# Row pitch of the split activation buffers h_hi and h_lo and of the feed-forward output y_ffn in SBUF

A Trainium2 kernel in raw Bass, reviewed for correctness before it was run.

## The reference

~~~python
import math
import jax, jax.numpy as jnp
from jax import lax
import numpy as np
D_MODEL = 1024
BATCH = 1
SEQ = 512
DEPTH = 2
MEM_LEN = 256
Q_BLOCK = 128
NSA_Q_BLOCK = 32
N_BUCKETS = 32
MAX_DISTANCE = 128
RMS_EPS = 1e-6
ROPE_THETA = 10000.0
NEG_INF = -1e30
D_FF = 2816
A_HEADS = 8
A_KV = 2
A_GRP = A_HEADS // A_KV
A_DH = 64
CMP_LEN = 32
CMP_STRIDE = 16
SLC_LEN = 64
SLC_TOP = 16
WIN = 512
FORCE_BONUS = 1e3
B_HEADS = 8
B_DH = 64
IDX_HEADS = 8
IDX_DH = 32
IDX_TOPK_MAX = 256
C_HEADS = 8
C_Q_RANK = 256
C_KV_RANK = 128
C_DN = 64
C_DR = 32
C_DV = 64
D_HEADS = 4
D_DH = 64
D_DV = 128
X_HEADS = 4
X_DH = 128
N_BIAS_HEADS = A_HEADS + B_HEADS + D_HEADS
EV_SIZES = (A_HEADS * A_DH, 6 * A_KV * A_DH, 3 * A_HEADS,
            B_HEADS * B_DH, B_DH, B_DH, IDX_HEADS * IDX_DH, IDX_DH, IDX_HEADS)
EV_IN = sum(EV_SIZES)
EV_OUT = A_HEADS * A_DH + B_HEADS * B_DH
OD_SIZES = (C_Q_RANK, C_KV_RANK, C_DR, D_HEADS * 2 * D_DH, D_HEADS * 2 * D_DH, D_HEADS * D_DV)
OD_IN = sum(OD_SIZES)
OD_OUT = C_HEADS * C_DV + D_HEADS * D_DV
kernel_name = 'hybrid_nsa_dsa_mla_diff_macaron_block'
def rmsnorm(x, g):
    x32 = x.astype(jnp.float32)
    y = x32 * lax.rsqrt(jnp.mean(x32 * x32, axis=-1, keepdims=True) + RMS_EPS)
    return (y * g.astype(jnp.float32)).astype(x.dtype)
def swiglu(h, wg, wu, wd):
    return (jax.nn.silu(h @ wg) * (h @ wu)) @ wd
def split_cols(p, sizes):
    return jnp.split(p, [int(c) for c in np.cumsum(sizes)[:-1]], axis=-1)
def masked_softmax(logits, mask):
    p = jax.nn.softmax(jnp.where(mask, logits, NEG_INF), axis=-1)
    return p * mask
def rel_bucket(dist):
    max_exact = N_BUCKETS // 2
    d = jnp.maximum(dist, 0)
    log_ratio = jnp.log(jnp.maximum(d, 1).astype(jnp.float32) / max_exact) / math.log(MAX_DISTANCE / max_exact)
    large = jnp.minimum(max_exact + (log_ratio * (N_BUCKETS - max_exact)).astype(jnp.int32), N_BUCKETS - 1)
    return jnp.where(d < max_exact, d, large)
def rel_bias(dist, tab):
    b = tab.astype(jnp.float32)[rel_bucket(dist)]
    nh = tab.ndim - 1
    return jnp.moveaxis(b, tuple(range(dist.ndim, dist.ndim + nh)), tuple(range(nh)))
def rope(x):
    S = x.shape[1]
    half = x.shape[-1] // 2
    inv = ROPE_THETA ** (-jnp.arange(half, dtype=jnp.float32) / half)
    ang = jnp.arange(S, dtype=jnp.float32)[:, None] * inv[None, :]
    shape = (S,) + (1,) * (x.ndim - 3) + (half,)
    cos, sin = jnp.cos(ang).reshape(shape), jnp.sin(ang).reshape(shape)
    x1 = x[..., :half].astype(jnp.float32)
    x2 = x[..., half:].astype(jnp.float32)
    return jnp.concatenate([x1 * cos - x2 * sin, x1 * sin + x2 * cos], axis=-1).astype(x.dtype)
def blockwise(fn, blk, *q_side):
    B, S = q_side[0].shape[:2]
    n = S // blk
    xs = tuple(jnp.moveaxis(a.reshape((B, n, blk) + a.shape[2:]), 1, 0) for a in q_side)
    out = lax.map(lambda a: fn(a[0], *a[1:]), (jnp.arange(n, dtype=jnp.int32),) + xs)
    return jnp.moveaxis(out, 0, 1).reshape((B, S) + out.shape[3:])
def gather_rows(a, idx):
    return jax.vmap(lambda ai, ii: ai[ii])(a, idx)
def nsa_mixer(q, kv6, gate_logits, tab, cmp_pe, cmp_w):
    B, S = q.shape[:2]
    q = q.reshape(B, S, A_KV, A_GRP, A_DH)
    gate_logits = gate_logits.reshape(B, S, A_KV, A_GRP, 3)
    kv6 = kv6.reshape(B, S, 6, A_KV, A_DH)
    k_c, v_c, k_s, v_s, k_w, v_w = (kv6[:, :, i] for i in range(6))
    tab_g = tab.reshape(N_BUCKETS, A_KV, A_GRP)
    scale = A_DH ** -0.5
    n_cmp = (S - CMP_LEN) // CMP_STRIDE + 1
    cmp_start = jnp.arange(n_cmp) * CMP_STRIDE
    cmp_end = cmp_start + CMP_LEN - 1
    tok = cmp_start[:, None] + jnp.arange(CMP_LEN)[None, :]
    k_cmp = jnp.einsum('bnlgd,lde->bnge', k_c[:, tok] + cmp_pe[0][:, None, :], cmp_w[0])
    v_cmp = jnp.einsum('bnlgd,lde->bnge', v_c[:, tok] + cmp_pe[1][:, None, :], cmp_w[1])
    n_sb = S // SLC_LEN
    n_top = min(SLC_TOP, n_sb)
    sb_start = jnp.arange(n_sb) * SLC_LEN
    overlap = ((cmp_start[:, None] < sb_start[None, :] + SLC_LEN)
               & (cmp_end[:, None] >= sb_start[None, :])).astype(jnp.float32)
    k_sb = k_s.reshape(B, n_sb, SLC_LEN, A_KV, A_DH).transpose(0, 3, 1, 2, 4)
    v_sb = v_s.reshape(B, n_sb, SLC_LEN, A_KV, A_DH).transpose(0, 3, 1, 2, 4)
    k_wp = jnp.pad(k_w, ((0, 0), (WIN, 0), (0, 0), (0, 0)))
    v_wp = jnp.pad(v_w, ((0, 0), (WIN, 0), (0, 0), (0, 0)))
    blk_ids = jnp.arange(n_sb)
    g_ids = jnp.arange(A_KV)[:, None, None]
    def block(qi, qb, gb):
        T = qb.shape[1]
        t = qi * T + jnp.arange(T)
        s_c = (jnp.einsum('btgrd,bngd->bgrtn', qb, k_cmp).astype(jnp.float32) * scale
               + rel_bias(t[:, None] - cmp_end[None, :], tab_g))
        p_c = masked_softmax(s_c, cmp_end[None, :] <= t[:, None])
        o_c = jnp.einsum('bgrtn,bngd->btgrd', p_c.astype(v_cmp.dtype), v_cmp)
        imp = jnp.einsum('bgrtn,nj->bgtj', p_c, overlap)
        cur = (t // SLC_LEN)[:, None]
        forced = (blk_ids == 0) | (blk_ids == cur) | (blk_ids == cur - 1)
        score = jnp.where(blk_ids <= cur, imp + FORCE_BONUS * forced, NEG_INF)
        _, sel = lax.top_k(score, n_top)
        k_sel = jax.vmap(gather_rows)(k_sb, sel).reshape(B, A_KV, T, n_top * SLC_LEN, A_DH)
        v_sel = jax.vmap(gather_rows)(v_sb, sel).reshape(B, A_KV, T, n_top * SLC_LEN, A_DH)
        pos = (sel[..., None] * SLC_LEN + jnp.arange(SLC_LEN)).reshape(B, A_KV, T, n_top * SLC_LEN)
        dist = t[:, None] - pos
        bias_s = jnp.moveaxis(tab_g.astype(jnp.float32)[rel_bucket(dist), g_ids], -1, 2)
        s_s = jnp.einsum('btgrd,bgtkd->bgrtk', qb, k_sel).astype(jnp.float32) * scale + bias_s
        p_s = masked_softmax(s_s, (dist >= 0)[:, :, None])
        o_s = jnp.einsum('bgrtk,bgtkd->btgrd', p_s.astype(v_sel.dtype), v_sel)
        k_win = lax.dynamic_slice_in_dim(k_wp, qi * T, T + WIN, axis=1)
        v_win = lax.dynamic_slice_in_dim(v_wp, qi * T, T + WIN, axis=1)
        s_pos = qi * T - WIN + jnp.arange(T + WIN)
        dist_w = t[:, None] - s_pos[None, :]
        vis_w = (dist_w >= 0) & (dist_w < WIN) & (s_pos[None, :] >= 0)
        s_w = (jnp.einsum('btgrd,bsgd->bgrts', qb, k_win).astype(jnp.float32) * scale
               + rel_bias(dist_w, tab_g))
        p_w = masked_softmax(s_w, vis_w)
        o_w = jnp.einsum('bgrts,bsgd->btgrd', p_w.astype(v_win.dtype), v_win)
        g = jax.nn.sigmoid(gb.astype(jnp.float32))
        o = g[..., 0:1] * o_c + g[..., 1:2] * o_s + g[..., 2:3] * o_w
        return o.astype(qb.dtype)
    out = blockwise(block, NSA_Q_BLOCK, q, gate_logits)
    return out.reshape(B, S, A_HEADS * A_DH)
def dsa_mixer(q, k, v, iq, ik, iw, tab):
    B, S = q.shape[:2]
    k_top = min(IDX_TOPK_MAX, S // 4)
    q = q.reshape(B, S, B_HEADS, B_DH)
    iq = iq.reshape(B, S, IDX_HEADS, IDX_DH)
    scale = B_DH ** -0.5
    key_pos = jnp.arange(S)
    def block(qi, qb, iqb, iwb):
        T = qb.shape[1]
        t = qi * T + jnp.arange(T)
        idx_logit = jax.nn.relu(jnp.einsum('bthd,bsd->bths', iqb, ik).astype(jnp.float32))
        idx_score = jnp.einsum('bth,bths->bts', iwb.astype(jnp.float32), idx_logit)
        idx_score = jnp.where(key_pos[None, :] <= t[:, None], idx_score, NEG_INF)
        _, sel = lax.top_k(idx_score, k_top)
        k_sel = gather_rows(k, sel)
        v_sel = gather_rows(v, sel)
        dist = t[:, None] - sel
        s = (jnp.einsum('bthd,btkd->bhtk', qb, k_sel).astype(jnp.float32) * scale
             + jnp.moveaxis(tab.astype(jnp.float32)[rel_bucket(dist)], -1, 1))
        p = masked_softmax(s, (dist >= 0)[:, None])
        o = jnp.einsum('bhtk,btkd->bthd', p.astype(v_sel.dtype), v_sel)
        return o.reshape(B, T, B_HEADS * B_DH)
    return blockwise(block, Q_BLOCK, q, iq, iw)
def mla_mixer(c_q, c_kv, k_rope, q_norm, kv_norm, w_uq, w_ukv):
    B, S = c_q.shape[:2]
    q = (rmsnorm(c_q, q_norm) @ w_uq).reshape(B, S, C_HEADS, C_DN + C_DR)
    q_nope, q_rope = q[..., :C_DN], rope(q[..., C_DN:])
    kv = (rmsnorm(c_kv, kv_norm) @ w_ukv).reshape(B, S, C_HEADS, C_DN + C_DV)
    k_nope, v = kv[..., :C_DN], kv[..., C_DN:]
    k_r = rope(k_rope)
    scale = (C_DN + C_DR) ** -0.5
    key_pos = jnp.arange(S)
    def block(qi, qn, qr):
        T = qn.shape[1]
        t = qi * T + jnp.arange(T)
        s = (jnp.einsum('bthd,bshd->bhts', qn, k_nope)
             + jnp.einsum('bthd,bsd->bhts', qr, k_r)).astype(jnp.float32) * scale
        p = masked_softmax(s, key_pos[None, :] <= t[:, None])
        o = jnp.einsum('bhts,bshd->bthd', p.astype(v.dtype), v)
        return o.reshape(B, T, C_HEADS * C_DV)
    return blockwise(block, Q_BLOCK, q_nope, q_rope)
def diff_mixer(q, k, v, lam, subln, tab, lam_init):
    B, S = q.shape[:2]
    q = q.reshape(B, S, D_HEADS, 2, D_DH)
    k = k.reshape(B, S, D_HEADS, 2, D_DH)
    v = v.reshape(B, S, D_HEADS, D_DV)
    lam32 = lam.astype(jnp.float32)
    lam_full = jnp.exp(jnp.sum(lam32[0] * lam32[1])) - jnp.exp(jnp.sum(lam32[2] * lam32[3])) + lam_init
    scale = D_DH ** -0.5
    key_pos = jnp.arange(S)
    def block(qi, qb):
        T = qb.shape[1]
        t = qi * T + jnp.arange(T)
        dist = t[:, None] - key_pos[None, :]
        s = jnp.einsum('bthed,bshed->behts', qb, k).astype(jnp.float32) * scale + rel_bias(dist, tab)
        p = masked_softmax(s, dist >= 0)
        a = p[:, 0] - lam_full * p[:, 1]
        o = jnp.einsum('bhts,bshd->bthd', a.astype(v.dtype), v)
        o = rmsnorm(o, subln) * (1.0 - lam_init)
        return o.reshape(B, T, D_HEADS * D_DV)
    return blockwise(block, Q_BLOCK, q)
def mem_xattn(h, m, wq, wkv, wo):
    B, S = h.shape[:2]
    q = (h @ wq).reshape(B, S, X_HEADS, X_DH)
    kv = (m @ wkv).reshape(B, m.shape[1], 2, X_HEADS, X_DH)
    k, v = kv[:, :, 0], kv[:, :, 1]
    s = jnp.einsum('bshd,bmhd->bhsm', q, k).astype(jnp.float32) * X_DH ** -0.5
    p = jax.nn.softmax(s, axis=-1)
    o = jnp.einsum('bhsm,bmhd->bshd', p.astype(v.dtype), v)
    return o.reshape(B, S, X_HEADS * X_DH) @ wo
def even_mixer(h, w_in, w_out, cmp_pe, cmp_w, rel_tab):
    qa, kva, ga, qb, kb, vb, iq, ik, iw = split_cols(h @ w_in, EV_SIZES)
    o_a = nsa_mixer(qa, kva, ga, rel_tab[:, :A_HEADS], cmp_pe, cmp_w)
    o_b = dsa_mixer(qb, kb, vb, iq, ik, iw, rel_tab[:, A_HEADS:A_HEADS + B_HEADS])
    return jnp.concatenate([o_a, o_b], axis=-1) @ w_out
def odd_mixer(h, w_in, w_out, q_norm, kv_norm, w_uq, w_ukv, lam, subln, rel_tab, lam_init):
    c_q, c_kv, k_rope, qd, kd, vd = split_cols(h @ w_in, OD_SIZES)
    o_c = mla_mixer(c_q, c_kv, k_rope, q_norm, kv_norm, w_uq, w_ukv)
    o_d = diff_mixer(qd, kd, vd, lam, subln, rel_tab[:, A_HEADS + B_HEADS:], lam_init)
    return jnp.concatenate([o_c, o_d], axis=-1) @ w_out
def setup_inputs(seed: int = 0) -> dict:
    key = jax.random.key(seed)
    ks = jax.random.split(key, 24)
    n_even = (DEPTH + 1) // 2
    n_odd = DEPTH // 2
    f32 = jnp.float32
    def dense(k, shape, fan_in):
        return jax.random.normal(k, shape, f32) * fan_in ** -0.5
    def gain(k, shape):
        return 1.0 + 0.05 * jax.random.normal(k, shape, f32)
    return {
        'x': jax.random.normal(ks[0], (BATCH, SEQ, D_MODEL), f32),
        'mem': jax.random.normal(ks[1], (BATCH, MEM_LEN, D_MODEL), f32),
        'rel_bias_table': 0.2 * jax.random.normal(ks[2], (N_BUCKETS, N_BIAS_HEADS), f32),
        'norm_pre': gain(ks[3], (DEPTH, 4, D_MODEL)),
        'norm_post': gain(ks[4], (DEPTH, 4, D_MODEL)),
        'mem_norm': gain(ks[5], (DEPTH, D_MODEL)),
        'ffn_wg': dense(ks[6], (DEPTH, 2, D_MODEL, D_FF), D_MODEL),
        'ffn_wu': dense(ks[7], (DEPTH, 2, D_MODEL, D_FF), D_MODEL),
        'ffn_wd': dense(ks[8], (DEPTH, 2, D_FF, D_MODEL), D_FF),
        'ev_w_in': dense(ks[9], (n_even, D_MODEL, EV_IN), D_MODEL),
        'ev_cmp_pe': 0.5 * jax.random.normal(ks[10], (n_even, 2, CMP_LEN, A_DH), f32),
        'ev_cmp_w': dense(ks[11], (n_even, 2, CMP_LEN, A_DH, A_DH), CMP_LEN * A_DH),
        'ev_w_out': dense(ks[12], (n_even, EV_OUT, D_MODEL), EV_OUT),
        'od_w_in': dense(ks[13], (n_odd, D_MODEL, OD_IN), D_MODEL),
        'od_q_norm': gain(ks[14], (n_odd, C_Q_RANK)),
        'od_kv_norm': gain(ks[15], (n_odd, C_KV_RANK)),
        'od_w_uq': dense(ks[16], (n_odd, C_Q_RANK, C_HEADS * (C_DN + C_DR)), C_Q_RANK),
        'od_w_ukv': dense(ks[17], (n_odd, C_KV_RANK, C_HEADS * (C_DN + C_DV)), C_KV_RANK),
        'od_lambda': 0.1 * jax.random.normal(ks[18], (n_odd, 4, D_DH), f32),
        'od_subln': gain(ks[19], (n_odd, D_DV)),
        'od_w_out': dense(ks[20], (n_odd, OD_OUT, D_MODEL), OD_OUT),
        'xa_wq': dense(ks[21], (DEPTH, D_MODEL, X_HEADS * X_DH), D_MODEL),
        'xa_wkv': dense(ks[22], (DEPTH, D_MODEL, 2 * X_HEADS * X_DH), D_MODEL),
        'xa_wo': dense(ks[23], (DEPTH, X_HEADS * X_DH, D_MODEL), X_HEADS * X_DH),
    }
def reference(x, mem, rel_bias_table, norm_pre, norm_post, mem_norm, ffn_wg, ffn_wu, ffn_wd,
              ev_w_in, ev_cmp_pe, ev_cmp_w, ev_w_out, od_w_in, od_q_norm, od_kv_norm, od_w_uq,
              od_w_ukv, od_lambda, od_subln, od_w_out, xa_wq, xa_wkv, xa_wo):
    for i in range(DEPTH):
        g_pre, g_post = norm_pre[i], norm_post[i]
        h = rmsnorm(x, g_pre[0])
        x = x + 0.5 * rmsnorm(swiglu(h, ffn_wg[i, 0], ffn_wu[i, 0], ffn_wd[i, 0]), g_post[0])
        h = rmsnorm(x, g_pre[1])
        if i % 2 == 0:
            e = i // 2
            y = even_mixer(h, ev_w_in[e], ev_w_out[e], ev_cmp_pe[e], ev_cmp_w[e], rel_bias_table)
        else:
            o = i // 2
            lam_init = 0.8 - 0.6 * math.exp(-0.3 * i)
            y = odd_mixer(h, od_w_in[o], od_w_out[o], od_q_norm[o], od_kv_norm[o], od_w_uq[o],
                          od_w_ukv[o], od_lambda[o], od_subln[o], rel_bias_table, lam_init)
        x = x + rmsnorm(y, g_post[1])
        h = rmsnorm(x, g_pre[2])
        m = rmsnorm(mem, mem_norm[i])
        x = x + rmsnorm(mem_xattn(h, m, xa_wq[i], xa_wkv[i], xa_wo[i]), g_post[2])
        h = rmsnorm(x, g_pre[3])
        x = x + 0.5 * rmsnorm(swiglu(h, ffn_wg[i, 1], ffn_wu[i, 1], ffn_wd[i, 1]), g_post[3])
    return x
_drawn_inputs = setup_inputs
def setup_inputs(seed=0):
    import zlib
    import numpy as np
    out = dict(_drawn_inputs(seed))
    spreads = {}
    factors = {'od_q_norm': 8.0, 'od_kv_norm': 3.786, 'od_subln': 14.03}
    for name, (base, spread) in spreads.items():
        noise = np.random.default_rng([zlib.crc32(name.encode()), seed]).standard_normal(out[name].shape)
        drawn = base * np.exp(spread * noise) if base else spread * noise
        out[name] = __import__('jax').numpy.asarray(drawn.astype(out[name].dtype))
    for name, factor in factors.items():
        out[name] = (out[name] * factor).astype(out[name].dtype)
    return out
~~~

## The kernel before

This version passed the check below.

Parts that the change does not touch are left out, as marked.

~~~python
import math
import numpy as np
import concourse.bass as bass
from concourse import mybir
F32, F32R, BF16, I32 = mybir.dt.float32, mybir.dt.float32r, mybir.dt.bfloat16, mybir.dt.int32
ACT, ALU = mybir.ActivationFunctionType, mybir.AluOpType
P = 128
D, T, MEM, DFF, DEPTH = 1024, 512, 256, 2816, 2
KC = D // P
NT = T // P
MT = MEM // P
FC = DFF // P
BUCKETS, MAX_DIST = 32, 128
A_HEADS, B_HEADS, C_HEADS, D_HEADS, X_HEADS = 8, 8, 8, 4, 4
BIAS_HEADS = A_HEADS + B_HEADS + D_HEADS
DH, IDX_HEADS, IDX_DH, TOPK = 64, 8, 32, 128
CMP_LEN, CMP_STRIDE = 32, 16
N_CMP = (T - CMP_LEN) // CMP_STRIDE + 1
GC = 32
DN, DR, DV = 64, 32, 128
EPS = 1e-6
NEG = -1e30
TAKEN = -3e38
LAM_INIT = 0.8 - 0.6 * math.exp(-0.3)
LINE = T + P - 1
LINE_BYTES = 128
RSQRT_SEED = float(0x5F340000)
NEWTON_A, NEWTON_B, HALLEY = 1.5254416, -0.5250442, 0.375
R = 4
HALF = (slice(0, T // 2), slice(T // 2, T))
LAG = (0, 0, 2, 5)
HALVED = {1: (7,), 3: (4, 5, 6, 7), 4: (7,), 5: (7,), 7: (4, 5, 6, 7), 8: (7,)}
POOL_LAST = 5
N_LOGIT, N_PROB, N_PROBT = 3, 5, 3
SCALE_AT, TURN_AT, OUT_AT = 3, 4, 6
DOWN_TILES = (8, 7, 7)
EV_IN, OD_IN = 19, 16
IQ, IK, VG, KB, QB, KCMP, VCMP, KS, VS, KW, VW, QA = 0, 2, 3, 4, 5, 9, 10, 11, 12, 13, 14, 15
CQ, CKV, KR, DQ, DK, DVT = 0, 2, 3, 4, 8, 12
C_ID, C_CAUSAL, C_ROPE, C_END = 0, P, P + T, P + 3 * T
G_PRE, G_POST, G_MEM, G_Q, G_KV, G_SUB = 0, 64, 128, 144, 146, 147
G_END = 148
def plan():
    units, chunks, u, c = {}, {}, 0, 0
    def add(name, nu, nc_):
        nonlocal u, c
        units[name], chunks[name] = u, c
        u, c = u + nu, c + nc_
    def ffn(n):
        add(f"up{n}", 2 * FC, 2 * FC)
        add(f"down{n}", 3 * KC, KC)
    def cross(n):
        add(f"xkv{n}", 2 * X_HEADS, 2 * X_HEADS)
        add(f"xq{n}", X_HEADS, X_HEADS)
        add(f"xo{n}", KC // 2, KC)
    ffn(0)
    add("ev_in", EV_IN, EV_IN)
    add("ev_out", KC, KC)
    cross(0)
    ffn(1)
    ffn(2)
    add("od_in", OD_IN, OD_IN)
    add("uq", 2, C_HEADS)
    add("ukv", 1, 4)
    add("od_out", KC, KC)
    cross(1)
    ffn(3)
    return units, chunks, u
def attention_jobs():
    even = []
    for f in range(A_HEADS // 2):
        for i in range(NT):
            even += [("cmp", f, i), ("slc", f, i), ("win", f, i), ("slc", f + 4, i), ("win", f + 4, i)]
    even += [("dsa", h + e, i) for h in range(0, B_HEADS, 2) for i in range(NT) for e in range(2)]
    diff = [(f"diff{e}", h, i) for h in range(D_HEADS) for i in range(NT) for e in range(2)]
    mla = [("mla", h, i) for h in range(C_HEADS) for i in range(NT)]
    cross = [("x", h, i) for h in range(X_HEADS) for i in range(NT)]
    return [even, cross, diff, mla, cross]
def build(nc, a):
    UNIT, CHUNK, N_UNITS = plan()
    JOBS = attention_jobs()
    JOB0 = [sum(len(j) for j in JOBS[:n]) for n in range(len(JOBS))]
    base = -(-nc.sbuf_base // LINE_BYTES) * LINE_BYTES
    class Region:
        def __init__(self, at):
            self.at = at
        def put(self, name, shape, dt):
            size = int(np.prod(shape[1:])) * (2 if dt == BF16 else 4)
            t = nc.alloc_sbuf_tensor_at(name, shape, dt, offset=self.at)
            self.at += -(-size // LINE_BYTES) * LINE_BYTES
            assert self.at <= nc.sbuf_usable_end, (name, self.at)
            return t
    def view_rows(t):
        return t[:].rearrange("p (i d) -> p i d", i=NT)
    keep = Region(base)
    x = keep.put("x_res", [P, KC, T], F32)
    raw = [keep.put(f"w_raw{j}", [P, KC * P], F32) for j in range(R)]
    w_hi = [keep.put(f"w_hi{j}", [P, KC * P], F32R) for j in range(R)]
    w_lo = [keep.put(f"w_lo{j}", [P, KC * P], F32R) for j in range(R)]
    at_h = keep.at
    h_hi = keep.put("h_hi", [P, KC, T], F32R)
    h_lo = keep.put("h_lo", [P, KC, T], F32R)
    y_ffn = Region(at_h).put("y_ffn", [P, KC, T], F32)
    r_sb = keep.put("r_tok", [P, T], F32)
    sq = [keep.put(f"sq{j}", [P, T], F32) for j in range(2)]
    sq_sum = keep.put("sq_sum", [P, T], F32)
    step = [keep.put(f"step{j}", [P, T], F32) for j in range(2)]
    gains = keep.put("gains", [P, G_END], F32)
    ident = keep.put("ident", [P, P], F32)
    ident_bf = keep.put("ident_bf", [P, P], BF16)
    columns = keep.put("columns", [P, 3], F32)
    ones, zero = columns[:, 0:1], columns[:, 1:2]
    row_ok = columns[:, 2:3]
    rs = keep.put("rsqrt_tmp", [P, 4, 16], F32)
    lam = keep.put("lam", [P, 8], F32)
    neg_max = keep.put("neg_max", [P, 8, 2], F32)
    row_sum = keep.put("row_sum", [P, 8, 2], F32)
    coef = keep.put("coef", [P, 8, 2], F32)
    at_var = keep.at
    m = Region(at_var)
    act_hi = m.put("act_hi", [P, FC, T], F32R)
    act_lo = m.put("act_lo", [P, FC, T], F32R)
    gate = [m.put(f"gate{j}", [P, T], F32) for j in range(2)]
    up = [m.put(f"up{j}", [P, T], F32) for j in range(2)]
    def attention_buffers(m, tag):
        return ([m.put(f"{tag}_logit{j}", [P, T], F32) for j in range(N_LOGIT)],
                [m.put(f"{tag}_prob{j}", [P, T], F32) for j in range(N_PROB)],
                [m.put(f"{tag}_probT{j}", [P, T], F32) for j in range(N_PROBT)])
    m = Region(at_var)
    ev = m.put("ev_proj", [P, EV_IN, T], F32)
    ev_v = m.put("ev_v_rows", [P, 3, NT, P], F32)
    v_pad = [[ev_v[:, 0, :, :], view_rows(step[0])], [ev_v[:, 1, :, :], view_rows(step[1])],
             [ev_v[:, 2, :, :], view_rows(sq[1])]]
    gates = m.put("gates", [P, NT, 3 * A_HEADS], F32)
    kc = m.put("k_cmp", [P, 2 * GC], F32)
    vc = m.put("v_cmp", [P, P], F32)
    cmp_prob = m.put("cmp_prob", [P, 2, NT, 2 * GC], F32)
    at = m.at
    ev_bufs = attention_buffers(m, "ev")
    n = Region(at)
    cmp_w = n.put("cmp_w", [P, 2, CMP_LEN // 2, DH], F32)
    cmp_x = n.put("cmp_x", [P, 2, CMP_LEN // 2, 2, N_CMP], F32)
    vcT = n.put("v_cmpT", [DH, 2, N_CMP], F32)
    ev_causal = n.put("ev_causal", [P, T], F32)
    taken_mask = m.put("sel_mask", [P, NT - 1, T], BF16)
    ev_strip = [m.put(f"ev_strip{j}", [P, T], F32) for j in range(4)]
    cmp_pe = m.put("cmp_pe", [P, 2, CMP_LEN], F32)
    top8 = m.put("top8", [P, NT - 1, 8], F32)
    at = m.at
    n = Region(at + 6144)
    relu = [n.put(f"relu{j}", [P, T], F32) for j in range(2)]
    score = [n.put(f"score{j}", [P, T], F32) for j in range(3)]
    ev_y = Region(at).put("ev_y", [P, KC, T], F32)
    k_st = [[Region(at + 4096 * n + 2048 * p).put(f"k_st{n}_{p}", [P, T], F32R) for p in range(2)] for n in range(4)]
    k_st.append([Region(at_var + 2048 * c).put(f"k_st4_{c}", [P, T], F32R) for c in (KCMP, VCMP)])
    q_st = [Region(at_var + 2048 * j).put(f"q_st{j}", [P, T], F32R) for j in range(4)]
    m = Region(at_var)
    at_od = m.at
    od = m.put("od_proj", [P, OD_IN, T], F32)
    dv = m.put("diff_v", [P, D_HEADS, NT, P], F32)
    od_bufs = attention_buffers(m, "od")
    cq_hi = m.put("cq_hi", [P, 2, T], F32R)
    cq_lo = m.put("cq_lo", [P, 2, T], F32R)
    ckv_hi = m.put("ckv_hi", [P, T], F32R)
    ckv_lo = m.put("ckv_lo", [P, T], F32R)
    at = m.at
    od_strip = [m.put(f"od_strip{j}", [P, T], F32) for j in range(3)]
    n = Region(at)
    od_causal = n.put("od_causal", [P, T], F32)
    rope_t = n.put("rope_table", [P, 2, T], F32)
    rope_x = od_bufs[1][0:4]
    at = m.at
    diff_o = m.put("diff_o", [P, D_HEADS, T], F32)
    diff_sq = m.put("diff_sq", [P, D_HEADS, T], F32)
    od_y = Region(at).put("od_y", [P, KC, T], F32)
    n = Region(at_od)
    mla_v = n.put("mla_v", [P, NT, T], F32)
    mla_q = n.put("mla_q", [P, C_HEADS, T], F32)
    mla_k = n.put("mla_k", [P, C_HEADS, T], F32)
    m = Region(at_var)
    mem_sb = m.put("mem_sb", [P, KC, MEM], F32)
    mem_hi = m.put("mem_hi", [P, KC, MEM], F32R)
    mem_lo = m.put("mem_lo", [P, KC, MEM], F32R)
    r_mem = m.put("r_mem", [P, MEM], F32)
    mem_sq = [m.put(f"mem_sq{j}", [P, MEM], F32) for j in range(2)]
    mem_sum = m.put("mem_sum", [P, MEM], F32)
    xq = m.put("x_q", [P, X_HEADS, T], F32)
    xkv = m.put("x_kv", [P, 2 * X_HEADS, MEM], F32)
    xv = m.put("x_v", [P, X_HEADS, MT, P], F32)
    x_bufs = attention_buffers(m, "x")
    x_y = m.put("x_y", [P, KC, T], F32)
    m = Region(at_var)
    onehot = m.put("onehot", [BUCKETS + 1, LINE + 1], F32)
    table = m.put("table", [BUCKETS + 1, BIAS_HEADS], F32)
    lines = m.put("lines", [BIAS_HEADS, LINE + 1], F32)
    lam_in = m.put("lam_in", [P, 4, DH], F32)
    lam_pr = m.put("lam_pr", [P, 2, DH], F32)
    lines_dram = nc.dram_tensor("bias_lines", [BIAS_HEADS, LINE + 1], F32, kind="Internal").ap()
    line_rows = nc.dram_tensor("bias_line_rows", [BIAS_HEADS, P, LINE + 1], F32, kind="Internal").ap()
    bank = [nc.alloc_psum_tensor(f"bank{b}", [P, 512], F32) for b in range(8)]
    B_STAT, B_RT = 4, 5
    B_T, B_O = (6, 7), (3, 4)
    B_STEP = (6, 7)
    B_SPARE = 7
    scaled_y = [bank[6][:, h] for h in HALF]
    hi_copy = bank[7][:, HALF[0]].bitcast(F32R)
    r_half = (bank[B_RT][:, HALF[0]], bank[B_STAT][:, HALF[1]])
    def bank_of(name, c, half=0):
        kind = name.rstrip("0123")
        if kind in ("up", "ev_in", "od_in") and c == R:
            return B_SPARE
        if kind == "down" and c == KC - 1 and half == 1:
            c -= 1
        return (CHUNK[name] + c) % R
    SQ_SLOTS = [t[:, h] for h in HALF for t in (step[0], step[1], sq[0], sq[1])]
    def sq_slot(i):
        half, c = divmod(i, KC)
        return sq_sum[:, HALF[half]] if c == 0 else SQ_SLOTS[(c - 1 + 7 * half) % 8]
    def post_buf(s, c):
        return (step[0], step[1], sq[0], sq[1])[c - 4] if len(HALVED[s]) > 1 else sq[1]
    B_S = [(0, 1, 2) if n == 3 else (0, 1, 2, 5) for n in range(5)]
    sems = {}
    def sem(name):
        sems.setdefault(name, nc.alloc_semaphore(name))
        return sems[name]
    raw_loaded = [sem(f"raw_loaded{j}") for j in range(R)]
    slot_taken = sem("slot_taken")
    hi_split = sem("hi_split")
    split_done = sem("split_done")
    unit_done = sem("unit_done")
    chunk_out = sem("chunk_out")
    silu_done = sem("silu_done")
    prod_done = sem("prod_done")
    act_hi_done = sem("act_hi_done")
    act_done = sem("act_done")
    sq_done = sem("sq_done")
    sq_added = sem("sq_added")
    pre_added = sem("pre_added")
    stat_done = sem("stat_done")
    rsqrt_done = sem("rsqrt_done")
    r_turned = sem("r_turned")
    r_copied = sem("r_copied")
    x_done = sem("x_done")
    hi_copied = sem("hi_copied")
    half_done = sem("half_done")
    half_copied = sem("half_copied")
    last_sq = sem("last_sq")
    hi_done = sem("hi_done")
    lo_done = sem("lo_done")
    dve_done = sem("dve_done")
    turned = sem("turned")
    rows_done = sem("rows_done")
    mask_done = sem("mask_done")
    krope_done = sem("krope_done")
    k_hi_done = sem("k_hi_done")
    k_lo_pool = sem("k_lo_pool")
    k_lo_done = sem("k_lo_done")
    q_hi_done = sem("q_hi_done")
    q_lo_done = sem("q_lo_done")
    cmp_x_done = sem("cmp_x_done")
    qk_done = sem("qk_done")
    logit_done = sem("logit_done")
    exp_done = sem("exp_done")
    probT_done = sem("probT_done")
    probT_copied = sem("probT_copied")
    pv_done = sem("pv_done")
    coef_done = sem("coef_done")
    scaled = sem("scaled")
    idx_done = sem("idx_done")
    relu_done = sem("relu_done")
    idx_added = sem("idx_added")
    cmp_zero = sem("cmp_zero")
    cmp_done = sem("cmp_done")
    pad_zero = sem("pad_zero")
    gate_exp = sem("gate_exp")
    lam_exp = sem("lam_exp")
    q_nope = sem("q_nope")
    mla_chunk = sem("mla_chunk")
    pool_rope = sem("pool_rope")
    rope_added = sem("rope_added")
    mla_ready = sem("mla_ready")
    diff_out = sem("diff_out")
    sub_sq = sem("sub_sq")
    sub_turned = sem("sub_turned")
    sub_normed = sem("sub_normed")
    sub_hi = sem("sub_hi")
    sub_lo = sem("sub_lo")
    const_in = sem("const_in")
    x_in = [sem(f"x_in{c}") for c in range(KC)]
    start_in = sem("start_in")
    lines_out = sem("lines_out")
    aux_in = sem("aux_in")
    out_done = sem("out_done")
    ones_set = sem("ones_set")
    AUX = {"ev": 48, "mem0": 64, "od": 96, "mem1": 112}
    SQ = {}
    n_sq = n_stat = n_rs = n_rt = n_cp = 0
    for kind, k in [("pre", 0), ("post", 1), ("pre", 1), ("mem", 0), ("post", 2), ("pre", 2), ("post", 3), ("pre", 3),
                    ("post", 4), ("pre", 4), ("post", 5), ("pre", 5), ("cq", 0), ("ckv", 0), ("sub", 0), ("mem", 1),
                    ("post", 6), ("pre", 6), ("post", 7), ("pre", 7), ("post", 8)]:
        SQ[kind, k] = dict(sq=n_sq, stat=n_stat, rs=n_rs, rt=n_rt, cp=n_cp)
        halved = kind in ("pre", "post") and k in HALVED
        pieces = (1 + (kind == "post")) if halved else 1
# ... lines 304 to 314 left out
    PRE_ADD = {s: sum((KC + POOL_LAST - 1 if k in HALVED else KC - 1) for k in range(s)) for s in range(9)}
# ... lines 316 to 330 left out
    V_ROWS = {"vg": 2, "ev_v": 3, "xv0": 10, "dv": 14, "xv1": 18}
    ev_heads = [h for f in range(A_HEADS // 2) for h in (f, f + 4)] + list(range(A_HEADS, A_HEADS + B_HEADS))
    STRIPS = {0: (ev_heads, ev_strip, [sem(f"ev_strip_in{j}") for j in range(4)], 2),
              2: (list(range(A_HEADS + B_HEADS, BIAS_HEADS)), od_strip, [sem(f"od_strip_in{j}") for j in range(3)], 1)}
    EV_POS = {h: k for k, h in enumerate(ev_heads)}
# ... lines 336 to 377 left out
    MEM_SHARES = (range(0, 1), range(1, 3), range(3, 8))
    LAST_UNITS = {"down": 3 * KC, "ev_out": KC, "od_out": KC, "xo": KC // 2}
    OUT_KEY = ["ev_o", "xo0", None, "od_o", "xo1"]
    SUB_AT = 5
    BUFS = [ev_bufs, x_bufs, od_bufs, od_bufs, x_bufs]
    INFO = [[kind_of((p, job)) for job in jobs] for p, jobs in enumerate(JOBS)]
# ... lines 384 to 416 left out
    with nc.Block() as block:
# ... lines 418 to 596 left out
        def _(pe):
# ... lines 598 to 661 left out
            def spare_unit(name):
# ... lines 663 to 665 left out
                for c in range(KC):
                    mm = product(bank_of(name, R), u % R, c, h_hi[:, c, :], h_lo[:, c, :], c == 0, c == KC - 1)
                mm.then_inc(unit_done, 1)
            def pre_norm(s, name):
                key, u0, c0 = ("pre", s), UNIT[name], CHUNK[name]
                for t in range(2 * KC + LAG[-1]):
                    for k in range(R):
# ... lines 673 to 679 left out
                        if i == 0:
                            pe.wait_ge(split_done, u0 + k + 1)
                            pe.wait_ge(chunk_out, c0 if len(HALVED[s]) == 1 and k >= 2 else c0 - R + k + 1)
                        mm = product((c0 + k) % R, (u0 + k) % R, c, h_hi[:, c, HALF[half]], h_lo[:, c, HALF[half]],
                                     c == 0, c == KC - 1, T // 2, T // 2 * half)
                        if i == 2 * KC - 1:
# ... lines 686 to 701 left out
            def pre_norm_by_halves(s, name):
                key, u0, c0 = ("pre", s), UNIT[name], CHUNK[name]
                for half in range(2):
                    for k in range(R):
# ... lines 706 to 708 left out
                        for c in range(4 * half, 4 * half + 4):
                            pe.wait_ge(lo_done, SPLIT[f"pre{s}"] + c + 1)
                            mm = product((c0 + k) % R, (u0 + k) % R, c, h_hi[:, c, :], h_lo[:, c, :], c == 0, c == KC - 1)
                        if half:
                            mm.then_inc(unit_done, 1)
# ... lines 714 to 718 left out
            def first_pre_norm():
                pe.wait_ge(split_done, 1)
                for c in range(KC):
                    pe.wait_ge(lo_done, c + 1)
                    mm = product(0, 0, c, h_hi[:, c, :], h_lo[:, c, :], c == 0, c == KC - 1)
                mm.then_inc(unit_done, 1)
                for k in range(1, R):
# ... lines 726 to 729 left out
                    for c in range(KC):
                        mm = product(k, k, c, h_hi[:, c, :], h_lo[:, c, :], c == 0, c == KC - 1)
                    mm.then_inc(unit_done, 1)
                    if k == 2:
# ... lines 734 to 737 left out
            def ffn(s, f):
                if s:
                    pre_norm(s, f"up{f}")
                else:
                    first_pre_norm()
                chunks(f"up{f}", 2 * FC, R + 1, h_hi, h_lo)
                name = f"down{f}"
                u0, c0 = UNIT[name], CHUNK[name]
# ... lines 746 to 849 left out
            def out_projection(name, s, mem):
                u0, c0 = UNIT[name], CHUNK[name]
                for k in range(KC):
# ... lines 853 to 856 left out
                    if k == R + 1:
                        turn_r(("mem", mem), MT)
                    chunk_of_unit(u0 + k, c0 + k, (u0 + k) % R, (c0 + k) % R, h_hi, h_lo)
                def fill(share):
                    if share == 0:
# ... lines 862 to 867 left out
            def even_mixer(s):
# ... lines 869 to 873 left out
                for k in range((NT - 1) * IDX_HEADS):
# ... lines 875 to 878 left out
                    pe.matmul(bank[banks[k % 3]][:, 0:P * (i + 1)], ev[e:e + IDX_DH, IQ + h // 4, P * i:P * i + P],
                              ev[e:e + IDX_DH, IK, 0:P * (i + 1)], start=True, stop=True).then_inc(idx_done, 1)
                chunks("ev_in", EV_IN - 2, R + 1, h_hi, h_lo)
                pe.wait_ge(relu_done, (NT - 1) * IDX_HEADS)
                pe.wait_ge(rows_done, V_ROWS["vg"] + 1)
# ... lines 884 to 896 left out
                mm.then_inc(cmp_done, 1)
                chunks("ev_in", EV_IN, EV_IN - 2, h_hi, h_lo)
                pe.wait_ge(chunk_out, c0 + EV_IN)
                pe.wait_ge(rows_done, V_ROWS["ev_v"] + 2 + 5)
# ... lines 901 to 905 left out
            def cross(s, n):
# ... lines 907 to 917 left out
                for c in range(R):
                    pe.wait_ge(split_done, u0 + c // 2 + 1)
                    pe.wait_ge(chunk_out, c0 + c - R + 1)
                    for k in range(X_HEADS):
                        mm = product((c0 + c) % R, (u0 + c // 2) % R, X_HEADS * (c % 2) + k, h_hi[:, k, :],
                                     h_lo[:, k, :], k == 0, k == X_HEADS - 1)
                    if c % 2:
                        mm.then_inc(unit_done, 1)
                for half, t in enumerate(HALF):
                    for c in range(R, KC):
# ... lines 928 to 931 left out
                        for k in range(X_HEADS):
                            mm = product(bank_of(f"xo{n}", c), (u0 + c // 2) % R, X_HEADS * (c % 2) + k, h_hi[:, k, t],
                                         h_lo[:, k, t], k == 0, k == X_HEADS - 1, T // 2, T // 2 * half)
                        mm.then_inc(half_done if half == 0 or c % 2 == 0 else unit_done, 1)
                        if half == 1 and c == R:
# ... lines 937 to 939 left out
            def odd_mixer(s):
                pre_norm(s, "od_in")
                c0 = CHUNK["od_in"]
                chunks("od_in", 8, R + 1, h_hi, h_lo)
                pe.wait_ge(sq_done, SQ["cq", 0]["sq"] + 2)
                sums(sq[0], NT, True, False)
                sums(sq[1], NT, False, True).then_inc(stat_done, 1)
                chunks("od_in", 12, 8, h_hi, h_lo)
                turn_r(("cq", 0), NT)
                pe.wait_ge(sq_done, SQ["ckv", 0]["sq"] + 1)
                sums(sq[0], NT, True, True).then_inc(stat_done, 1)
                chunks("od_in", OD_IN, 12, h_hi, h_lo)
                pe.wait_ge(mla_ready, 2)
                turn_r(("ckv", 0), NT)
# ... lines 954 to 1023 left out
        def _(act):
            def pre_norm_parts(s):
# ... lines 1026 to 1030 left out
                for c in range(KC):
# ... lines 1032 to 1035 left out
                    g = G_PRE + KC * s + c
                    act.activation(h_hi[:, c, :], x[:, c, :], ACT.Copy, scale=gains[:, g:g + 1]).then_inc(hi_done, 1)
                    if not late:
                        square(c)
                for c in range(KC if late else 0):
                    square(c)
            def pre_norm_halves(s, name, y):
# ... lines 1043 to 1049 left out
                for i in range(2 * KC):
# ... lines 1051 to 1055 left out
                    act.activation(hi_copy, x[:, c, t], ACT.Copy, scale=gains[:, g:g + 1]).then_inc(hi_copied, 1)
                    act.activation(h_hi[:, c, t], x[:, c, t], ACT.Copy, scale=gains[:, g:g + 1]).then_inc(hi_done, 1)
                    square(i)
                pre_norm_r(s)
# ... lines 1060 to 1102 left out
            def ffn(s, f, before=None):
# ... lines 1104 to 1106 left out
                with act.Fori(0, FC // 2) as i:
                    for p in range(2):
                        act.wait_ge(chunk_out, 4 * i + c0 + 2 * p + 1)
                        act.activation(gate[p][:], gate[p][:], ACT.Silu).then_inc(silu_done, 1)
                halved_squares(s + 1, f"down{f}", y_ffn)
            def copy_rows(key, k, dst, tiles):
                n = TURN[key] + k
# ... lines 1114 to 1128 left out
            def attention(phase, hooks={}):
# ... lines 1130 to 1159 left out
                def output_leaves(s):
# ... lines 1161 to 1166 left out
                    else:
                        rows, chunk = out_rows(phase, f)
                        act.activation(h_hi[rows, chunk, :], src[rows, :], ACT.Copy).then_inc(hi_done, 1)
                for s in range(len(infos) + OUT_AT + 1):
                    if TURN_AT <= s < len(infos) + TURN_AT:
# ... lines 1172 to 1192 left out
            def even_mixer(s):
                pre_norm_halves(s, "down0", y_ffn)
                act.dma_start(cmp_w[:], a["cmp_w"]).then_inc(aux_in, 16)
                act.dma_start(cmp_pe[:], a["cmp_pe"]).then_inc(aux_in, 16)
# ... lines 1197 to 1251 left out
            def odd_mixer(s):
                pre_norm_halves(s, "down2", y_ffn)
                first_strips(2)
                c0 = CHUNK["od_in"]
# ... lines 1256 to 1283 left out
                def sub_high(h):
                    act.wait_ge(sub_normed, h + 1)
                    act.activation(h_hi[:, 4 + h, :], diff_o[:, h, :], ACT.Copy).then_inc(sub_hi, 1)
                attention(3, hooks={SUB_AT * (h + 1) + 2: lambda h=h: sub_high(h) for h in range(D_HEADS)})
                act.wait_ge(sub_lo, D_HEADS)
# ... lines 1289 to 1313 left out
            ffn(3, 1, ("xo0", x_y))
            ffn(4, 2, ("down1", y_ffn))
            odd_mixer(5)
            cross(6, 1)
            ffn(7, 3, ("xo1", x_y))
        @block.vector
        def _(dve):
# ... lines 1321 to 1360 left out
            def pre_norm(s, c):
                g = G_PRE + KC * s + c
                dve.wait_ge(hi_done, SPLIT[f"pre{s}"] + c + 1)
                dve.scalar_tensor_tensor(h_lo[:, c, :], x[:, c, :], gains[:, g:g + 1], h_hi[:, c, :].bitcast(F32),
                                         ALU.mult, ALU.subtract).then_inc(lo_done, 1)
            def pre_norm_r(s):
# ... lines 1367 to 1391 left out
            def seam_halves(s, name, y):
# ... lines 1393 to 1397 left out
                B_FROM = 3
# ... lines 1399 to 1420 left out
                def low(i):
                    half, c = divmod(i, KC)
                    t, g = HALF[half], G_PRE + KC * s + c
                    dve.wait_ge(hi_copied, HI0[s] + i + 1)
                    dve.scalar_tensor_tensor(h_lo[:, c, t], x[:, c, t], gains[:, g:g + 1], hi_copy.bitcast(F32),
                                             ALU.mult, ALU.subtract).then_inc(lo_done, 1)
                scaled(0)
# ... lines 1428 to 1465 left out
            def ffn(s, f):
# ... lines 1467 to 1484 left out
                with dve.Fori(0, FC // 2 - 2) as i:
                    for p in range(2):
                        pair(i, 2, p, (c0 + 2 * p) % R)
                halved_chunks(s + 1, f"down{f}", y_ffn, lambda c: 3 * (c + 1))
                seam_halves(s + 1, f"down{f}", y_ffn)
            def memory(n):
                key = ("mem", n)
# ... lines 1492 to 1501 left out
            def attention(phase, hooks={}):
# ... lines 1503 to 1543 left out
                def low(s):
                    f = infos[s]["out"][0]
                    rows, chunk = out_rows(phase, f)
                    dve.wait_ge(hi_done, SPLIT[OUT_KEY[phase]] + f + 1)
                    dve.tensor_tensor(h_lo[rows, chunk, :], bank[B_O[f % 2]][rows, :], h_hi[rows, chunk, :].bitcast(F32),
                                      ALU.subtract).then_inc(lo_done, 1)
                for s in range(n + OUT_AT + 2):
# ... lines 1551 to 1633 left out
            def odd_mixer(s):
# ... lines 1635 to 1676 left out
                def sub_low(h):
                    dve.wait_ge(sub_hi, h + 1)
                    dve.tensor_tensor(h_lo[:, 4 + h, :], diff_o[:, h, :], h_hi[:, 4 + h, :].bitcast(F32),
                                      ALU.subtract).then_inc(sub_lo, 1)
                hooks = {SUB_AT * (h + 1) + 1: lambda h=h: norm_sub(h) for h in range(D_HEADS)}
# ... lines 1682 to 1744 left out
def kernel(x, mem, rel_bias_table, norm_pre, norm_post, mem_norm, ffn_wg, ffn_wu, ffn_wd,
# ... lines 1746 to 1791 left out
    for name, value in ins.items():
        arrays[f"in_{name}"] = np.ascontiguousarray(value)
        aps[name] = nc.dram_tensor(f"in_{name}", value.shape, F32, kind="ExternalInput").ap()
    aps["out"] = nc.dram_tensor("out", (P, KC, T), F32, kind="ExternalOutput").ap()
# ... lines 1796 to 1800 left out
~~~

## The change

The change stores each 512-column chunk of `h_hi`, `h_lo` and `y_ffn` at a pitch of 520 columns, so that neighbouring chunks no longer start exactly 2048 bytes apart. The tensors are allocated with `T + STEP_COLS` columns, and the names are bound to the view `[:, :, 0:T]`. Every existing use therefore still sees a `[P, KC, T]` operand. Schedule, semaphores and arithmetic stay as they were.

~~~diff
--- before.py
+++ after.py
@@ -23,8 +23,9 @@
 TAKEN = -3e38
 LAM_INIT = 0.8 - 0.6 * math.exp(-0.3)
 LINE = T + P - 1
 LINE_BYTES = 128
+STEP_COLS = 8
 RSQRT_SEED = float(0x5F340000)
 NEWTON_A, NEWTON_B, HALLEY = 1.5254416, -0.5250442, 0.375
 R = 4
 HALF = (slice(0, T // 2), slice(T // 2, T))
@@ -97,11 +98,11 @@
     raw = [keep.put(f"w_raw{j}", [P, KC * P], F32) for j in range(R)]
     w_hi = [keep.put(f"w_hi{j}", [P, KC * P], F32R) for j in range(R)]
     w_lo = [keep.put(f"w_lo{j}", [P, KC * P], F32R) for j in range(R)]
     at_h = keep.at
-    h_hi = keep.put("h_hi", [P, KC, T], F32R)
-    h_lo = keep.put("h_lo", [P, KC, T], F32R)
-    y_ffn = Region(at_h).put("y_ffn", [P, KC, T], F32)
+    h_hi = keep.put("h_hi", [P, KC, T + STEP_COLS], F32R)[:, :, 0:T]
+    h_lo = keep.put("h_lo", [P, KC, T + STEP_COLS], F32R)[:, :, 0:T]
+    y_ffn = Region(at_h).put("y_ffn", [P, KC, T + STEP_COLS], F32)[:, :, 0:T]
     r_sb = keep.put("r_tok", [P, T], F32)
     sq = [keep.put(f"sq{j}", [P, T], F32) for j in range(2)]
     sq_sum = keep.put("sq_sum", [P, T], F32)
     step = [keep.put(f"step{j}", [P, T], F32) for j in range(2)]
~~~

## The check

The check is the build for the chip, then a run in the instruction-level simulator with its race detector on. The run must end, and the outputs must be finite and agree with the reference within bounds. The ways it can end:

A. it passes
B. a data race: two accesses to the same memory (SBUF, PSUM or DRAM) that nothing orders, a PSUM bank conflict among them
C. a semaphore race: a wait that different increments can meet, or an increment or clear that is not ordered with a wait and can change what the wait sees
D. deadlock or hang: instructions wait on each other for ever, whether the build finds the cycle, the simulator stops, or the run times out
E. NaN or inf turns up in an output or on the way
F. wrong values: finite, but they differ from the reference by more than the check allows
G. a read of memory that was never written or still holds another tile's data, or an access out of bounds
H. the build refuses the kernel: no space, an operand or instruction that the hardware rules do not allow, or a check of the builder such as low-precision accumulation
I. the chip stops the program with an error

## The review, before the run

**SBUF space (highest risk).** Each padded tensor takes 8 × 520 × 4 = 16640 bytes instead of 16384. That is 130 lines of 128 bytes, so `put` adds no rounding. `h_hi` and `h_lo` together push `at_var` up by 512 bytes, from base + 112896 to base + 113408.

The regions above `at_var` then end as follows:
- Feed-forward: 45056 + 45056 + 4096 + 4096 = 98304.
- Even mixer: `at` is 82432. `score`, `ev_y` and the last `k_st` at `at + 14336` all end at 98816.
- Odd mixer: `diff_sq` and `od_y` end at 98304.
- Cross: `x_y` ends at 88064.

The worst case is base + 113408 + 98816 = base + 212224; before the change it was base + 211712. The Trainium skill's page "SBUF — State Buffer" gives 224 KiB active per partition, with about 208 KiB (212992 bytes) left after the descriptor scratch. That leaves about 768 bytes for what `nc.sbuf_base`, rounded to 128, holds beyond the scratch. A few lines beyond the scratch fit, but the value of `sbuf_base` is not shown. The assertion `self.at <= nc.sbuf_usable_end` would stop the build if it did not fit. This place deserves the least trust.

**Aliasing of `y_ffn` and `h_hi`.** Both start at `at_h` and both have the 520-column pitch, so chunk c of one still lies exactly on chunk c of the other. `y_ffn` ends at `at_h + 16640`, which is where `h_lo` begins, so it does not spill into `h_lo`. If only one of the two had been padded, chunk c would have overlapped two chunks and escaped the existing waits; that is not the case here.

**Other overlays.** `k_st`, `q_st`, `k_st4`, `ev_y`, `od_y` and the `mla_*` buffers are placed from `at`, `at_var` or `at_od`, all of which move together. `at_h` is used only for `y_ffn` in the shown code. No shown placement assumes a 2048-byte chunk step inside `h_hi`.

**Handle turned into view.** The three names are now access patterns rather than tensor handles. The shown uses are `h_hi[:, c, :]`, `h_hi[:, c, HALF[half]]`, `h_hi[rows, chunk, :]` and `h_hi[:, 4 + h, :].bitcast(F32)`, plus passing the object to `chunks` and the seam helpers. Slicing a view again is already the kernel's practice with DRAM views and the `view_rows` results. `bitcast` was always applied to a slice, as in `bank[7][:, HALF[0]].bitcast(F32R)`, and the element size does not change. No shown use flattens (c t).

**Operand rules.** Dim 0 still steps one full row, now 4160 elements, and slicing keeps that. Each operand is one contiguous run of 512 or 256 elements. Chunk starts are multiples of 2080 bytes, so fp32 and fp32r alignment holds. Start partitions do not change.

**Uninitialised reads.** The eight pad columns per chunk are never written. `[:, :, 0:T]` excludes them, and a later `:` resolves to T columns. The half slices end at 512. No read reaches the padding.

**Ordering.** No instruction, wait or increment moves. For example, `low` in `seam_halves` still waits `hi_copied` at `HI0[s] + i + 1`, and `pre_norm` still waits `hi_done` at `SPLIT[...] + c + 1`. Producers and consumers name the same logical chunk, and chunks remain disjoint. Counts over every `Fori` trip are the same as in the passing version. The loops shown index `gate[p]` and banks, not a hard-coded chunk step of `h_hi`.

**PSUM.** Bank choice and matmul shapes do not change: the products that read `h_hi` and `h_lo` have 512 or 256 output columns in one bank.

**Numerics.** The same values are rounded and accumulated in the same order.

The remaining doubt is the unseen base address and, less likely, a helper body that needs a handle or a fixed pitch.

A 88%, B 1%, C 0.5%, D 0.5%, E 1%, F 2%, G 1%, H 5.5%, I 0.5%.

Forecast: A

## The result

The version passed the check. It also gave the right result on a Trainium2 chip.

## An earlier try

An earlier version of this change read memory that it had not written, or went out of bounds:

~~~text
RuntimeError: Attempt to read data for sbuf tensor y_ffn_64 (id: 21) accessed memory that's potentially conflicting with
  - h_hi_62 (line 90, 
~~~

From that version to this one:

~~~diff
--- before.py
+++ after.py
@@ -95,19 +95,19 @@
         return t[:].rearrange("p (i d) -> p i d", i=NT)
     keep = Region(base)
     x = keep.put("x_res", [P, KC, T], F32)
     raw = [keep.put(f"w_raw{j}", [P, KC * P], F32) for j in range(R)]
     w_hi = [keep.put(f"w_hi{j}", [P, KC * P], F32R) for j in range(R)]
     w_lo = [keep.put(f"w_lo{j}", [P, KC * P], F32R) for j in range(R)]
     at_h = keep.at
     h_hi = keep.put("h_hi", [P, KC, T + STEP_COLS], F32R)[:, :, 0:T]
     h_lo = keep.put("h_lo", [P, KC, T + STEP_COLS], F32R)[:, :, 0:T]
-    y_ffn = Region(at_h).put("y_ffn", [P, KC, T], F32)
+    y_ffn = Region(at_h).put("y_ffn", [P, KC, T + STEP_COLS], F32)[:, :, 0:T]
     r_sb = keep.put("r_tok", [P, T], F32)
     sq = [keep.put(f"sq{j}", [P, T], F32) for j in range(2)]
     sq_sum = keep.put("sq_sum", [P, T], F32)
     step = [keep.put(f"step{j}", [P, T], F32) for j in range(2)]
     gains = keep.put("gains", [P, G_END], F32)
     ident = keep.put("ident", [P, P], F32)
     ident_bf = keep.put("ident_bf", [P, P], BF16)
     columns = keep.put("columns", [P, 3], F32)
     ones, zero = columns[:, 0:1], columns[:, 1:2]
~~~

## Which parts matter

Each of these was run through the same check:

- the change without its part at lines 101 to 103 (from `h_hi = keep.put("h_hi", [P, KC, T], F32R)`) of the kernel before: passed the check

## Why

The version passed, and it also gave the right result on a Trainium2 chip. The explanation rests on one overlay, three handles turned into views, and a space budget.

**The overlay of `y_ffn` on `h_hi`.** Both are placed at `at_h`, by `h_hi = keep.put(...)` and `Region(at_h).put("y_ffn", ...)`. In this version both have a pitch of 520 columns, or 2080 bytes. Chunk c of either one occupies bytes 2080c to 2080c + 2047 from `at_h`, and its two column halves also coincide.

The order then follows from the data flow at a seam. `act.activation(h_hi[:, c, t], x[:, c, t], ACT.Copy, ...)` writes one half-chunk of `h_hi` from the same half-chunk of `x`. That piece of `x` must first have taken in the matching piece of the normalised `y_ffn`. So the bytes being overwritten belong to a piece that has already been used. The waits that enforce this are partly in lines left out, but they passed before the change, and piece-for-piece coincidence is unchanged.

**The slip that breaks it.** The earlier try padded `h_hi` and `h_lo` but left `y_ffn` at 2048 bytes per chunk.
- `h_hi` chunk c then started 32c bytes later than `y_ffn` chunk c.
- Its first half ran 32c bytes, or 8c columns, into the second half of `y_ffn` chunk c.
- Its second half ran 32c bytes into the start of `y_ffn` chunk c + 1, for c from 1 to 6.

In `low`, `divmod(i, KC)` takes half 0 of every chunk before half 1 of any. On the same order, the first-half write to `h_hi` chunk 1 lands on 8 columns of `y_ffn` that are not due until eight pieces later. The tool reported a read of `y_ffn_64` that touched memory potentially conflicting with `h_hi_62`, which fits this overlap. The diff from that try to this version is the `y_ffn` line alone, so that line decides the outcome. Which piece conflicted first is not shown.

**The boundary with `h_lo`.** `y_ffn` now takes 8 × 2080 = 16640 bytes, exactly the size of `h_hi`. It ends where `h_lo` begins.

**The padding.** Nothing writes the eight extra columns. Binding the names to `[:, :, 0:T]` keeps a later `:` at 512 columns, and the halves end at 512. Binding the full allocation instead would have made `h_hi[:, c, :]` 520 wide, which no longer matches the 512-column operands beside it (not run).

**Space.** `at_var` rises by 512 bytes. The even mixer reaches highest, ending 98816 bytes above `at_var`; the feed-forward and odd-mixer regions both end at 98304. `put` asserts `self.at <= nc.sbuf_usable_end`. The build passed, so the extra lines fit. The exact value of `sbuf_base` is not shown.

**What is not settled.** The run without the part at lines 101 to 103 passed, but it removes all the padding together. It returns to the old layout and says nothing about any single line. Padding `h_lo` alone, or `y_ffn` alone, was not run. No timing is shown, so whether the new pitch gains speed is open.

## On a chip

The chip run shown gave the right result, so the layout is not in doubt for the inputs used there. What neither run settles is whether a 2080-byte pitch is any faster; nothing shown measures it.

## The review in hindsight

The forecast was right. The deciding step was the paragraph on aliasing, which compared the pitch of both tensors at `at_h` and added: "If only one of the two had been padded, chunk c would have overlapped two chunks and escaped the existing waits". The earlier try did exactly that with `y_ffn` unpadded, and the check refused it.

That paragraph could have gone one step further. Counted in halves, the skewed write also enters the second half of the same chunk, by 32c bytes, and on the half-by-half order that piece is due eight pieces later. The start of chunk c + 1 has already been used by the time the second half of chunk c is written.

The space budget was named as the place of least trust because `sbuf_base` was not visible. That was fair, and the build settled it. `at` in the even mixer is 82432, because `taken_mask` (3072 bytes) is placed from `m`, after the attention buffers. The even mixer therefore ends at 98816, and the worst case is base + 212224 (before the change base + 211712), set by the even mixer.

## What to carry to other kernels

When the pitch of a buffer changes, list every other buffer placed on the same start address and check that each logical piece still covers the same bytes, in the units in which the kernel orders them (here half-chunks). Waits that name chunks were placed for the layouts they were written with, so when the two layouts differ every overlap has to be checked again; the earlier try lost the protection with one unpadded line. Also check that the names still resolve to the old shape and that the space assertion still holds for the tallest region.
